# A change to a kernel

A Trainium2 kernel in raw Bass. Each change is traced through the code before it is run; then its result is given, and at the end why.

## The inputs

From the reference program:

~~~python
D_MODEL = 1024
BATCH = 1
SEQ = 512
DEPTH = 1
HG_HEADS = 4
HG_KDIM = 128
HG_VDIM = 128
HG_WIDTH = HG_HEADS * HG_KDIM
HG_CHUNK = 64
ATT_GROUPS = ((128, 1), (512, 4), (2048, 16))
ATT_HEADS_PER_GROUP = 4
ATT_HEAD_DIM = 128
N_ATT_HEADS = ATT_HEADS_PER_GROUP * len(ATT_GROUPS)
ATT_QKV_WIDTH = N_ATT_HEADS * ATT_HEAD_DIM
ATT_WIDTH = ATT_HEADS_PER_GROUP * ATT_HEAD_DIM
ATT_BLOCK = 128
ALIBI_MAX = 8.0
COL_WIDTHS = (HG_WIDTH, HG_WIDTH, HG_HEADS * HG_VDIM, HG_HEADS * HG_VDIM,
              ATT_QKV_WIDTH, ATT_QKV_WIDTH, ATT_QKV_WIDTH, D_MODEL, D_MODEL)
IN_COLS = sum(COL_WIDTHS)
D_FF = 2816
CONV_W = 3
N_MOD = 6
EPS = 1e-6
kernel_name = "hybrid_hgrn2_dilated_attn_convffn_adaln"
_drawn_inputs = setup_inputs
def setup_inputs(seed: int = 0) -> dict:
    key = jax.random.key(seed)
    ks = jax.random.split(key, 18)
    nrm = jax.random.normal
    f32 = jnp.float32
    D = D_MODEL
    return {
        "x": nrm(ks[0], (BATCH, SEQ, D), f32),
        "c": nrm(ks[1], (BATCH, D), f32),
        "w_ada": nrm(ks[2], (DEPTH, D, N_MOD * D), f32) * (0.5 * D ** -0.5),
        "b_ada": nrm(ks[3], (DEPTH, N_MOD * D), f32) * 0.01,
        "g_norm_mix": 1.0 + 0.02 * nrm(ks[4], (DEPTH, D), f32),
        "w_in": nrm(ks[5], (DEPTH, D, IN_COLS), f32) * D ** -0.5,
        "lb_logits": 0.1 * nrm(ks[6], (DEPTH + 1, HG_WIDTH), f32),
        "g_hg_norm": 1.0 + 0.02 * nrm(ks[7], (DEPTH, HG_HEADS, HG_VDIM), f32),
        "w_branch_a": nrm(ks[8], (DEPTH, HG_HEADS * HG_VDIM, D), f32) * (HG_HEADS * HG_VDIM) ** -0.5,
        "w_branch_b": nrm(ks[9], (DEPTH, ATT_WIDTH, D), f32) * ATT_WIDTH ** -0.5,
        "w_out": nrm(ks[10], (DEPTH, D, D), f32) * D ** -0.5,
        "g_norm_ffn": 1.0 + 0.02 * nrm(ks[11], (DEPTH, D), f32),
        "w_up": nrm(ks[12], (DEPTH, D, 2 * D_FF), f32) * D ** -0.5,
        "conv_w": nrm(ks[13], (DEPTH, CONV_W, D_FF), f32) * CONV_W ** -0.5,
        "conv_b": 0.01 * nrm(ks[14], (DEPTH, D_FF), f32),
        "w_down": nrm(ks[15], (DEPTH, D_FF, D), f32) * D_FF ** -0.5,
        "g_final": 1.0 + 0.02 * nrm(ks[16], (D,), f32),
    }
def setup_inputs(seed=0):
    import zlib
    import numpy as np
    out = dict(_drawn_inputs(seed))
    spreads = {}
    factors = {'b_ada': 3.143,
     'g_norm_mix': 4.412,
     'lb_logits': 8.0,
     'g_hg_norm': 7.074,
     'g_norm_ffn': 13.767,
     'conv_b': 39.059,
     'g_final': 8.287}
    for name, (base, spread) in spreads.items():
        noise = np.random.default_rng([zlib.crc32(name.encode()), seed]).standard_normal(out[name].shape)
        drawn = base * np.exp(spread * noise) if base else spread * noise
        out[name] = __import__('jax').numpy.asarray(drawn.astype(out[name].dtype))
    for name, factor in factors.items():
        out[name] = (out[name] * factor).astype(out[name].dtype)
    return out
~~~

## The kernel

This version passes the check below. Parts that the changes do not touch are left out, as marked.

~~~python
from contextlib import ExitStack
import numpy as np
import concourse.bass as bass
from concourse import mybir
F32 = mybir.dt.float32
F32R = mybir.dt.float32r
I8 = mybir.dt.int8
ALU = mybir.AluOpType
ACT = mybir.ActivationFunctionType
AX_X = mybir.AxisListType.X
P = 128
D = 1024
S = 512
KT = D // P
# ... lines 15 to 38 left out
U_UP = U_OUT + 4
# ... lines 40 to 45 left out
SLOT_DIAG = 4
SLOT_LEVEL = 6
SLOT_KDT, SLOT_UPD, SLOT_O, SLOT_SS = 12, 13, 15, 16
SLOT_STAT = U_PAIR + 3 * PAIRS + 2
# ... lines 50 to 56 stand in the diff
    _n = MOD_FIRST + sum(len(v) for v in MOD_UNITS.values())
    MOD_UNITS[_u] = tuple(range(_n, _n + (2 if _u in MOD_TWICE else 1)))
def pair(p):
    g = p // 2
# ... lines 61 to 63 left out
def plan_banks():
    uses, table, turn = [0] * 8, {}, {"gemm": 0, "small": 0, "rows": 0, "start": 0, "mod1": 0, "fourth": 0, "turn": 0}
    def use(name, pool):
        banks = {"gemm": (0, 1, 2), "small": (3, 4, 5, 6, 7), "rows": (2,), "start": (3, 4),
                 "mod1": (5,), "fourth": (7,),
# ... lines 69 to 73 left out
    use("cT", "mod1")
    use("vec", "rows")
    for k in range(KT):
        use(("xT", 0, k), "start")
    for j in range(KT // 2):
        use(("mod1", j), "mod1")
# ... lines 80 to 87 left out
    for half in range(2):
# ... lines 89 to 142 left out
BANKS = plan_banks()
# ... lines 144 to 151 left out
def layer_kernel(nc, x, c, w_ada, b_ada, g_norm_mix, w_in, lb_logits, g_hg_norm, w_branch_a, w_branch_b, w_out,
                 g_norm_ffn, w_up, conv_w, conv_b, w_down, g_final, out):
    with ExitStack() as ctx:
# ... lines 155 to 157 left out
        raw = [at(f"w_raw{i}", 120 + 8 * i, [P, 2048]) for i in range(2)]
        whi = [at(f"w_hi{i}", 136 + 8 * i, [P, 2048], F32R) for i in range(2)]
# ... lines 160 to 163 left out
        h_hi = at("h_hi", 168, [P, KT, S], F32R)
        h_lo = at("h_lo", 184, [P, KT, S], F32R)
        x_in = at("x_in", 0, [P, TT, D])
        xn_in = at("xn_in", 16, [P, TT, D])
        ada = [at(f"ada{j}", 32 + 16 * j, [P, KT, 512]) for j in range(KT // 2)]
        part = at("part", 96, [P, 2, 512])
# ... lines 170 to 221 left out
        B_ADA, G_MIX, G_FFN, G_HG, LB, N_VEC = 0, 48, 56, 64, 68, 76
        off = 200.0
        def small(name, cols, rows=P, dt=F32):
# ... lines 225 to 229 left out
        ones = small("ones", P)
# ... lines 231 to 235 left out
        vec_rows = small("vec_rows", P, N_VEC)
        conv_rows = small("conv_rows", P, 88)
# ... lines 238 to 241 left out
        csilu = small("csilu", 8)
# ... lines 243 to 261 left out
        bank = [ctx.enter_context(nc.psum_tensor(f"bank{i}", [P, 512], F32)) for i in range(8)]
        def sem(name):
            return ctx.enter_context(nc.semaphore(name))
        full = [sem(f"bank_full{b}") for b in range(8)]
        free = [sem(f"bank_free{b}") for b in range(8)]
        raw_in = [sem(f"raw_in{i}") for i in range(2)]
        hi_done = sem("hi_done")
# ... lines 269 to 275 left out
        ada_in = [[sem(f"ada_in{j}_{half}") for half in range(2)] for j in range(KT // 2)]
# ... lines 277 to 291 left out
        xn_done = [sem("xn_act"), sem("xn_dve")]
        xn2_done = [sem(f"xn_ffn_tile{t}") for t in range(TT)]
        h2_tmp_done, h2_hi_done = sem("h2_tmp_done"), sem("h2_hi_done")
# ... lines 295 to 302 stand in the diff
        f_done, logf_done = sem("f_done"), sem("logf_done")
        d1_done, e_done, z_done, p_done = sem("d1_done"), sem("e_done"), sem("z_done"), sem("p_done")
        eg_done, kdif_done, ke_done, kdec_done = sem("eg_done"), sem("kdif_done"), sem("ke_done"), sem("kdec_done")
# ... lines 306 to 320 left out
        def claim(eng, name):
            b, n = BANKS[name]
            if n:
                eng.wait_ge(free[b], n)
            return bank[b]
        def filled(ins, name):
            ins.then_inc(full[BANKS[name][0]], 1)
        def ready(eng, name):
            b, n = BANKS[name]
            eng.wait_ge(full[b], n + 1)
            return bank[b]
        def release(ins, name):
            ins.then_inc(free[BANKS[name][0]], 1)
        def evacuated(eng, name):
            b, n = BANKS[name]
            eng.wait_ge(free[b], n + 1)
        def h_part(k):
            return h_tmp[:, k % 4, :]
        HALF = [slice(0, S // 2), slice(S // 2, S)]
# ... lines 340 to 347 left out
        def cols_of(w, c0):
            return w[0][:, bass.ds(c0, 256)].rearrange("(k p) c -> p k c", p=P)
        def unit_source(u):
            if u < U_PAIR:
                return cols_of(w_in, 256 * u)
            if u < U_HG:
                p, what = divmod(u - U_PAIR, 3)
                return cols_of(w_in, (C_AQ, C_AK, C_AV)[what] + 256 * p)
            if u < U_GA:
                return cols_of(w_in, C_HG + 256 * (u - U_HG))
            if u < U_A:
                return cols_of(w_in, C_GATES + 256 * (u - U_GA))
# ... lines 360 to 362 left out
            return cols_of(w_out, 256 * (u - U_OUT))
# ... lines 364 to 367 left out
        def _(sp):
            def rows(dst, r0, src, n):
                sp.dma_start(dst[r0:r0 + n, :], src).then_inc(vec_in, 16)
            def load_unit(u, src, slot):
                sp.wait_ge(hi_done, u - 1)
                sp.wait_ge(lo_done, u - 1)
                width = src.shape[2]
                sp.dma_start(raw[slot][:, :].rearrange("p (k c) -> p k c", c=width), src).then_inc(raw_in[slot], 16)
# ... lines 376 to 398 stand in the diff
                if u == U_B + 2:
                    ready(sp, ("g", U_B - 1, 3))
                    sp.wait_ge(yblo_done, HEADS)
                    sp.dma_start(x1[:, :, :], x_tok).then_inc(x_again, 16)
                    sp.dma_start(gf_row[:, :], g_final.rearrange("(a d) -> a d", a=1).broadcast_to([P, D])).then_inc(gf_in, 16)
                if u >= 3:
                    load_unit(u, unit_source(u), u % 2)
                if u - 1 == MOD_SLOT:
                    ready(sp, ("o", HEADS - 1))
                for n in MOD_UNITS.get(u - 1, ()):
                    if n >= MOD_FIRST + 2:
                        sp.wait_ge(part_done, n - MOD_FIRST - 1)
                    sp.dma_start(ada2[n % 2][:, :, :], cols_of(w_ada, 256 * n)).then_inc(ada2_in[n % 2], 16)
            with sp.Fori(0, FT // 2) as i:
                load_unit(2 * i + U_UP, cols_of(w_up, i * 256), 0)
                load_unit(2 * i + U_UP + 1, cols_of(w_up, i * 256 + D_FF), 1)
            def down_rows(i):
                return w_down[0][bass.ds(i * 256, 256), :].rearrange("(k p) c -> p k c", p=P)
            with sp.Fori(0, FT // 4) as i:
# ... lines 418 to 420 left out
            for t in range(TT - 2):
                sp.wait_ge(y_done, t + 1)
                sp.dma_start(out_tok[:, t, :], x1[:, t, :]).then_inc(out_done, 16)
            for t, half in ((TT - 2, 1), (TT - 1, 0), (TT - 1, 1), (TT - 2, 0)):
                cols = slice(512 * half, 512 * half + 512)
                sp.wait_ge(y_last[2 * (t - TT + 2) + half], 1)
                sp.dma_start(out_tok[:, t, cols], x1[:, t, cols]).then_inc(out_done, 16)
            sp.wait_ge(out_done, 16 * (TT + 2))
        @block.gpsimd
        def _(pool):
# ... lines 431 to 440 left out
            link(pool.memset(ones[:, :], 1.0))
            link(pool.memset(mhalf[:, :], -0.5))
            pool.memset(epsc[:, :], EPS).then_inc(consts, 1)
            def inverse_root(first, n):
                cols = slice(first, first + n)
                link(pool.tensor_scalar(rstd[:, cols], ssq[:, cols], 1.0 / D, EPS, ALU.mult, ALU.add))
# ... lines 447 to 464 left out
                    pool.affine_select(out=m, in_=m, compare_op=ALU.is_ge, fill=0.0, base=half - 1,
                                       pattern=[[0, 4], [2 * half, nb], [0, half]],
                                       channel_multiplier=-1).then_inc(masks_done, 1)
# ... lines 468 to 474 stand in the diff
                                   ALU.subtract).then_inc(h2_lo_done[half][1], 1)
            def root2(t):
                pool.wait_ge(ssq_done, t + 1)
                pool.tensor_tensor(rstd[:, TT + t:TT + t + 1], ssq[:, TT + t:TT + t + 1], mhalf[:, 0:1],
                                   ALU.pow).then_inc(rstd_done, 1)
            def low_part(u, slot):
                pool.wait_ge(hi_done, u + 1)
                for i in range(4):
                    cols = slice(512 * i, 512 * i + 512)
                    ins = pool.tensor_tensor(wlo[slot][:, cols], raw[slot][:, cols], whi[slot][:, cols].bitcast(F32),
                                             ALU.subtract)
# ... lines 486 to 488 left out
            def low_share(j, u):
                cols = slice(512 * j, 512 * j + 512)
                if j < KT // 2 - 1:
                    pool.wait_ge(hi_share, 2 * j + u + 1)
                else:
                    pool.wait_ge(hi_done, u + 1)
                pool.tensor_tensor(wlo[u][:, cols], raw[u][:, cols], whi[u][:, cols].bitcast(F32),
                                   ALU.subtract).then_inc(lo_share if j < KT // 2 - 1 else lo_done, 1)
# ... lines 497 to 502 stand in the diff
            build_distances()
            for u, levels in ((3, (0,)), (4, (1, 2)), (5, (3, 4, 5))):
                low_part(u, u % 2)
# ... lines 506 to 524 left out
            def final_weight(t, cols):
                pool.wait_ge(x2_done, 2 * t + (2 if cols.stop == D else 1))
# ... lines 527 to 531 left out
            for t in range(TT - 2):
                final_weight(t, slice(0, D))
# ... lines 534 to 536 left out
                inverse_root(col, 1)
            final_weight(TT - 2, slice(512, D))
            last_root(TT - 2)
            final_weight(TT - 1, slice(0, 512))
# ... lines 541 to 558 stand in the diff
                act.wait_ge(mod1_done, j + 1)
# ... lines 560 to 566 stand in the diff
                    act.activation(h_hi[:, k, :], h_part(k), ACT.Copy).then_inc(h_hi_done, 1)
            def high_share(j, u):
                cols = slice(512 * j, 512 * j + 512)
                act.activation(whi[u][:, cols], raw[u][:, cols],
                               ACT.Copy).then_inc(hi_share if j < KT // 2 - 1 else hi_done, 1)
            act.wait_ge(consts, 1)
            act.activation(pick[:, :], ident[0:HEADS, 0:HEADS], ACT.Copy).then_inc(pick_done, 1)
# ... lines 574 to 577 left out
            act.wait_ge(rstd_done, 1)
            for t in range(TT - 1):
                act.activation(xn_in[:, t, :], x_in[:, t, :], ACT.Copy, scale=rstd[:, t:t + 1]).then_inc(xn_done[0], 1)
            for j in range(KT // 2):
# ... lines 582 to 589 stand in the diff
                    act.activation(lb[:, :], lbd[:, :], ACT.Sigmoid).then_inc(lb_done, 1)
            def small_results(u):
                if u == SLOT_DIAG:
                    act.wait_ge(f_done, HEADS)
# ... lines 594 to 603 left out
                if u == SLOT_KDT + 1:
                    b = ready(act, ("kdT", TT - 1))
                    release(act.activation(kd[:, TT - 1, :], b[:, :], ACT.Copy), ("kdT", TT - 1))
                if u == SLOT_O + 1:
                    for h in range(HEADS):
                        b = ready(act, ("o", h))
                        release(act.activation(o_sb[:, h, :], b[:, :], ACT.Copy), ("o", h))
# ... lines 611 to 635 left out
                if SLOT_BC < u <= SLOT_BC + HEADS:
                    h = u - SLOT_BC - 1
                    act.wait_ge(ybfull_done, h + 1)
                    act.activation(yb_hi[:, h, :], og[:, 0, h, :], ACT.Copy).then_inc(ybhi_done, 1)
                if u in (SLOT_ROW + 1, SLOT_ROW + 2):
# ... lines 641 to 643 left out
                    for i in range(2):
                        b = ready(act, ("row", w, i))
                        row = (g1_row, g2_row)[w]
                        release(act.activation(row[:, 512 * i:512 * i + 512], b[:, :], ACT.Copy), ("row", w, i))
# ... lines 648 to 681 left out
            def evacuate(u):
# ... lines 683 to 703 left out
                elif U_HG <= u < U_GA:
# ... lines 705 to 710 left out
                    for t in range(2):
                        h = 2 * (u - U_HG) + t
                        act.wait_ge(yfull_done, h + 1)
                        act.activation(ya_hi[:, h, :], yh[:, h, :], ACT.Copy).then_inc(yahi_done, 1)
# ... lines 715 to 721 left out
                elif U_B <= u < U_OUT:
                    if u == U_B:
                        act.wait_ge(yblo_done, HEADS)
                    for t in range(4):
                        f = 4 * (u - U_B) + t
                        act.wait_ge(mfull_done, f + 1)
                        act.activation(m_hi[:, f, :], sgb[:, f, :], ACT.Copy).then_inc(mhi_done, 1)
# ... lines 729 to 743 left out
            def high_h2(half, k):
# ... lines 745 to 750 left out
                act.activation(h_hi[:, k, HALF[half]], h2_part(half, k), ACT.Copy).then_inc(h2_hi_done, 1)
# ... lines 752 to 765 left out
            with act.Fori(0, FT // 2) as i:
                for t in range(2):
                    bk, n = BANKS[f"gate{t}"]
                    act.wait_ge(full[bk], i + (n + 1))
                    act.activation(conv[:, t, :], bank[bk][:, :], ACT.Identity,
                                   scale=CW[:, bass.ds(2 * i + (2 * FT + t), 1)],
                                   bias=CW[:, bass.ds(2 * i + (3 * FT + t), 1)]).then_inc(conv0_done, 1)
                high_part(0, 8 * (U_UP + 4) + 16 * i)
                for t in range(2):
                    bk, n = BANKS[f"gate{t}"]
                    act.wait_ge(free[bk], i + (n + 1))
                    act.activation(gelu[:, t, :], conv[:, t, :], ACT.Gelu_apprx_tanh).then_inc(gelu_done, 1)
                for t in range(2):
                    bk, n = BANKS[f"val{t}"]
                    act.wait_ge(free[bk], i + (n + 1))
                    act.activation(act_hi[:, bass.ds(2 * i + t, 1), :].rearrange("p a s -> p (a s)"), gelu[:, t, :],
                                   ACT.Copy).then_inc(ahi_done, 1)
                high_part(1, 8 * (U_UP + 4) + 16 * i)
            for u in range(U_DOWN + 2, N_UNITS):
                unit_high(u)
            def scaled_out(t, cols, landed):
                act.wait_ge(xg_done, t + 1)
                act.activation(x1[:, t, cols], xg[:, t, cols], ACT.Copy,
                               scale=rstd[:, 2 * TT + t:2 * TT + t + 1]).then_inc(landed, 1)
            def square(t, half):
                act.wait_ge(x2_done, 2 * t + half + 1)
                cols = slice(512 * half, 512 * half + 512)
                act.activation(squares[:, t, cols], x1[:, t, cols], ACT.Square,
                               accum_out=ssp[:, 2 * t + half:2 * t + half + 1]).then_inc(sq_done, 1)
            for t in range(TT):
                square(t, 0)
                if t == TT - 1:
                    act.wait_ge(rstd_done, 2 + TT + t - 1)
                    scaled_out(t - 1, slice(512, D), y_last[1])
                square(t, 1)
                if 0 < t < TT - 1:
                    act.wait_ge(rstd_done, 2 + TT + t - 1)
                    scaled_out(t - 1, slice(0, D), y_done)
            act.wait_ge(rstd_done, 2 + TT + TT - 1)
            scaled_out(TT - 1, slice(0, 512), y_last[2])
        @block.tensor
        def _(pe):
            def mm(o, lhsT, rhs, start=True, stop=True, **kw):
                return pe.matmul(o, lhsT, rhs, start=start, stop=stop, **kw)
# ... lines 810 to 813 left out
            b = claim(pe, "cT")
            filled(transpose(b[:, 0:KT], c_rows[:, :]), "cT")
            def vector_rows():
                pe.wait_ge(vec_in, 16 * 7)
                b = claim(pe, "vec")
                transpose(b[:, 0:N_VEC], vec_rows[:, :])
                filled(transpose(b[:, N_VEC:N_VEC + 88], conv_rows[:, :]), "vec")
            def modulation(b, col, n, sums):
                pe.wait_ge(part_done, n - MOD_FIRST + 1)
# ... lines 823 to 842 stand in the diff
                if k == 0:
                    pe.wait_ge(xn_done[0], TT - 1)
                    pe.wait_ge(xn_done[1], 1)
                for t in range(TT):
                    ins = transpose(b[:, t * P:(t + 1) * P], xn_in[:, t, k * P:(k + 1) * P])
                filled(ins, ("xT", 0, k))
            def unit_parts(u, slot, width):
                pe.wait_ge(lo_done, u + 1)
                return [w[slot][:, :].rearrange("p (k c) -> p k c", c=width) for w in (whi, wlo)]
            def three_passes(o, lhs, rhs, k, last_k, start=None, skip=False):
                for i, (a, bb) in enumerate(((0, 0), (0, 1), (1, 0))):
                    ins = mm(o, lhs[a], rhs[bb], start=(k == 0 and i == 0) if start is None else start and i == 0,
                             stop=k == last_k and i == 2, skip_group_check=skip)
                return ins
            def feature_tile(o, parts, c0, acts, kts=KT):
                for k in range(kts):
                    ins = three_passes(o, [w[:, k, c0:c0 + P] for w in parts], [a[:, k, :] for a in acts], k, kts - 1)
                return ins
            def token_tile(o, parts, acts, tokens, kts=range(KT)):
                for k in kts:
                    if acts[0] is m_hi:
                        pe.wait_ge(mlo_done, k + 1)
                    ins = three_passes(o, [tokens(a[:, k, :]) for a in acts], [w[:, k, :] for w in parts], k, KT - 1)
# ... lines 866 to 868 left out
            def turned(half):
                for j in range(KT // 2):
                    b = claim(pe, ("xT2", half, j))
# ... lines 872 to 876 left out
                    filled(ins, ("xT2", half, j))
            def first_two_tiles(u, width):
                slot = 2 if u == 2 else u % 2
                hi, lo = (w[slot][:, :].rearrange("p (k c) -> p k c", c=width) for w in (whi, wlo))
                tokens_out = tiles_of(u) == 4 and u < U_A
                a_hi, a_lo = (h_hi, h_lo) if u < U_A else (ya_hi, ya_lo) if u < U_B else (yb_hi, yb_lo)
                kts = KT if u < U_A else HEADS
                pe.wait_ge(hi_done, u + 1)
# ... lines 885 to 888 left out
                def one_pass(t, k, w, a, start, stop):
                    tile, o = slice(t * P, (t + 1) * P), bank[BANKS["g", u, t][0]]
                    if tokens_out:
                        return mm(o[:, 0:256], a[:, k, tile], w[:, k, :], start, stop, skip_group_check=True)
                    return mm(o[:, :], w[:, k, tile], a[:, k, :], start, stop, skip_group_check=True)
                for t in range(2):
                    claim(pe, ("g", u, t))
# ... lines 896 to 903 left out
            def products(u):
# ... lines 905 to 911 left out
                parts = unit_parts(u, 2 if u == 2 else u % 2, width)
# ... lines 913 to 948 left out
            def small(u):
# ... lines 950 to 976 left out
                if u in (SLOT_UPD, SLOT_UPD + 1):
                    for c in (range(4) if u == SLOT_UPD else range(4, NCHUNK - 1)):
                        t, rows = c // 2, slice(64 * (c % 2), 64 * (c % 2) + 64)
# ... lines 980 to 984 left out
                if u == SLOT_O:
# ... lines 986 to 990 left out
                    for h in range(HEADS):
                        b = claim(pe, ("o", h))
                        for t in range(TT):
                            tok = slice(t * P, (t + 1) * P)
                            mm(b[:, tok], hv[:, t, h * P:(h + 1) * P], scT[:, h, tok], start=t == 0, stop=False,
                               skip_group_check=True)
# ... lines 997 to 1007 left out
                for p in range(PAIRS):
# ... lines 1009 to 1023 left out
                    if u == s + 1:
                        for hh in range(2):
# ... lines 1026 to 1028 left out
                            for n in range(n_blocks):
                                j, col = block_bank(p, n)
                                ins = transpose(bb[j][:, col:col + P], prob[:, hh, n * P:(n + 1) * P])
                                if n == n_blocks - 1 or block_bank(p, n + 1)[0] != j:
                                    filled(ins, ("T", p, hh, j))
                    if u == s + 2:
# ... lines 1035 to 1040 left out
                        for hh in range(2):
                            b = claim(pe, ("O", p, hh))
# ... lines 1043 to 1045 left out
                            for n, (q, k) in enumerate(blocks):
                                first = n == 0 or blocks[n - 1][0] != q
                                last = n == len(blocks) - 1 or blocks[n + 1][0] != q
                                ins = mm(b[:, q * P:(q + 1) * P], va[:, k, hh * P:(hh + 1) * P],
                                         probT[:, hh, n * P:(n + 1) * P], first, last)
                            filled(ins, ("O", p, hh))
                if u in (SLOT_STAT, SLOT_STAT + 1):
                    name, src = (("mT", nmax), ("sT", ssum))[u - SLOT_STAT]
                    for g in range(NG):
                        b = claim(pe, (name, g))
# ... lines 1056 to 1058 left out
                        filled(ins, (name, g))
                if SLOT_BC <= u < SLOT_BC + HEADS:
# ... lines 1061 to 1063 left out
                    for g in range(NG):
                        b = claim(pe, ("bc", h, g))
                        rows = pick[:, h:h + 1].broadcast_to([HEADS, P])
                        mm(b[:, :], rows, wg_hi[:, g, :], stop=False)
                        filled(mm(b[:, :], rows, wg_lo[:, g, :], start=False), ("bc", h, g))
                if u in (SLOT_ROW, SLOT_ROW + 1):
                    w = u - SLOT_ROW
                    pe.wait_ge(gp_done, 1)
                    for i in range(2):
                        b = claim(pe, ("row", w, i))
# ... lines 1074 to 1076 left out
                        filled(ins, ("row", w, i))
                if u in MOD_UNITS:
                    b = claim(pe, ("mod2", u))
                    for i, n in enumerate(MOD_UNITS[u]):
                        ins = modulation(b, 2 * i, n, part2[n % 4])
                    filled(ins, ("mod2", u))
            def growing_products(j, u):
                if j < KT // 2 - 1:
                    pe.wait_ge(lo_share, 2 * j + u + 1)
# ... lines 1086 to 1106 stand in the diff
                    growing_products(j - 1, 1)
# ... lines 1108 to 1114 stand in the diff
                if u >= 2:
                    products(u)
                small(u)
            def two_banks(name):
                return [BANKS[f"{name}{t}"] for t in range(2)]
            def up_step(bks, parts, k, cols, last):
                for t, (bk, _) in enumerate(bks):
                    ins = three_passes(bank[bk][:, cols], [a[:, k, t * P:(t + 1) * P] for a in parts],
                                       [a[:, k, cols] for a in (h_hi, h_lo)], k, KT - 1, skip=True)
                    if k == KT - 1 and last:
                        ins.then_inc(full[bk], 1)
            def up_tiles(name, half, i):
                parts = unit_parts(2 * i + U_UP + half, half, 256)
                for bk, n in two_banks(name):
                    pe.wait_ge(free[bk], i + n)
                for k in range(KT):
                    up_step(two_banks(name), parts, k, slice(0, S), True)
            def first_values():
                hi, lo = (w[1][:, :].rearrange("p (k c) -> p k c", c=256) for w in (whi, wlo))
                pe.wait_ge(hi_done, U_UP + 2)
                for bk, n in two_banks("val"):
                    pe.wait_ge(free[bk], n)
                for k in range(KT):
                    for t, (bk, _) in enumerate(two_banks("val")):
                        for a in (h_hi, h_lo):
                            mm(bank[bk][:, :], hi[:, k, t * P:(t + 1) * P], a[:, k, :], k == 0 and a is h_hi, False,
                               skip_group_check=True)
                pe.wait_ge(lo_done, U_UP + 2)
                for t, (bk, _) in enumerate(two_banks("val")):
                    for k in range(KT):
                        ins = mm(bank[bk][:, :], lo[:, k, t * P:(t + 1) * P], h_hi[:, k, :], False, k == KT - 1,
                                 skip_group_check=True)
                    ins.then_inc(full[bk], 1)
            parts = unit_parts(U_UP, 0, 256)
            for bk, n in two_banks("gate"):
                pe.wait_ge(free[bk], n)
            for half in range(2):
                for k in range(KT):
                    h2_low_wait(pe, half, k)
                    up_step(two_banks("gate"), parts, k, HALF[half], half == 1)
# ... lines 1155 to 1160 left out
            for i in range(FT // 2):
                u = U_DOWN + i
                parts = unit_parts(u, u % 2, 1024)
                pe.wait_ge(alo_done, 2 * i + 2)
                for t in range(TT):
                    tok = slice(t * P, (t + 1) * P)
                    for half in range(2):
                        if i == 0:
                            claim(pe, ("y", t, half))
                        for kk in range(2):
                            k = 2 * i + kk
                            ins = three_passes(bank[2 * t + half][:, :], [a[:, k, tok] for a in (act_hi, act_lo)],
                                               [w[:, kk, half * 512:half * 512 + 512] for w in parts], k, FT - 1)
                        if i == FT // 2 - 1:
                            filled(ins, ("y", t, half))
# ... lines 1176 to 1178 left out
        def _(dve):
# ... lines 1180 to 1187 left out
            release(tt(csilu[:, :], csig[:, :], b[:, 0:KT], ALU.mult), "cT")
            evacuated(dve, "cT")
            n_part = [0, 0]
            def partial_sums(unit, sums):
                for k in range(KT):
                    dst = sums if k % 2 == 0 else unit[:, 1, :]
                    sc = csilu[:, k:k + 1]
# ... lines 1195 to 1198 left out
                        ins = ts(dst, unit[:, k, :], sc, None, ALU.mult)
                    ins.then_inc(part_chain[k % 2], 1)
                    n_part[k % 2] += 1
                for i in range(2):
# ... lines 1203 to 1227 stand in the diff
                tt(mod[:, cols], b[:, 0:2], vec[:, B_ADA + 2 * j:B_ADA + 2 * j + 2], ALU.add)
                release(tt(mod[:, scales], b[:, 2:4], vec[:, B_ADA + KT + 2 * j:B_ADA + KT + 2 * j + 2], ALU.add), ("mod1", j))
                evacuated(dve, ("mod1", j))
                stt(a1[:, cols], mod[:, scales], 1.0, vec[:, G_MIX + 2 * j:G_MIX + 2 * j + 2], ALU.add,
# ... lines 1232 to 1238 stand in the diff
                   ALU.subtract).then_inc(h2_lo_done[half][0], 1)
            dve.wait_ge(rstd_done, 1)
            t = TT - 1
            dve.wait_ge(x_in_s[t], 16)
            ts(xn_in[:, t, :], x_in[:, t, :], rstd[:, t:t + 1], None, ALU.mult).then_inc(xn_done[1], 1)
            for j in range(KT // 2):
                pair_sums(j)
                if j == 0:
                    b = ready(dve, "vec")
# ... lines 1248 to 1258 stand in the diff
                b = ready(dve, ("xT2", half, k // 2))
                if k >= 4:
                    h2_low_wait(dve, half, k - 4)
# ... lines 1262 to 1267 left out
            def small_results(u):
# ... lines 1269 to 1275 left out
                if u - 1 in MOD_UNITS:
                    units = MOD_UNITS[u - 1]
                    b = ready(dve, ("mod2", u - 1))
                    cols = slice(2 * units[0], 2 * units[-1] + 2)
                    release(tt(mod[:, cols], b[:, 0:2 * len(units)], vec[:, cols], ALU.add), ("mod2", u - 1))
                if u == max(MOD_UNITS) + 1:
                    for v in MOD_UNITS:
                        evacuated(dve, ("mod2", v))
                    stt(a2[:, :], mod[:, 32:40], 1.0, vec[:, G_FFN:G_FFN + 8], ALU.add, ALU.mult)
# ... lines 1285 to 1294 left out
                if u == SLOT_KDT:
# ... lines 1296 to 1299 left out
                    tt(dc, pc[:, :, CHUNK - 1:CHUNK].broadcast_to([P, HEADS * NCHUNK, CHUNK]), pc, ALU.subtract).then_inc(kdif_done, 1)
# ... lines 1301 to 1355 left out
            def level_factors(j):
# ... lines 1357 to 1364 left out
                tt(v["d"][:, :, 0, :], total, v["p"][:, :, 0, :], ALU.subtract).then_inc(d1_done, 1)
# ... lines 1366 to 1417 left out
            def group_weights():
# ... lines 1419 to 1436 left out
                tt(wg_lo[:, :, :], m_row[:, :, :], wg_hi[:, :, :].bitcast(F32), ALU.subtract).then_inc(crow_done, 1)
            def merge_groups(h):
# ... lines 1439 to 1446 left out
                tt(yb_lo[:, h, :], og[:, 0, h, :], yb_hi[:, h, :].bitcast(F32), ALU.subtract).then_inc(yblo_done, 1)
            def evacuate(u):
# ... lines 1449 to 1484 left out
                elif u < U_GA:
# ... lines 1486 to 1492 left out
                    for t in range(2):
                        h = 2 * (u - U_HG) + t
                        dve.wait_ge(yahi_done, h + 1)
                        tt(ya_lo[:, h, :], yh[:, h, :], ya_hi[:, h, :].bitcast(F32), ALU.subtract).then_inc(yalo_done, 1)
# ... lines 1497 to 1505 left out
                elif U_B <= u < U_OUT:
                    for t in range(4):
# ... lines 1508 to 1513 left out
                        tt(m_lo[:, f, :], sgb[:, f, :], m_hi[:, f, :].bitcast(F32), ALU.subtract).then_inc(mlo_done, 1)
# ... lines 1515 to 1581 left out
            with dve.Fori(0, FT // 2) as i:
# ... lines 1583 to 1592 left out
                for t in range(2):
# ... lines 1594 to 1596 left out
                    tt(gelu[:, t, :], gelu[:, t, :], bank[bk][:, :], ALU.mult).then_inc(free[bk], 1)
                for t in range(2):
# ... lines 1599 to 1601 left out
                    tt(lo, gelu[:, t, :], hi.bitcast(F32), ALU.subtract).then_inc(alo_done, 1)
# ... lines 1603 to 1646 left out
~~~

## The check

Each version is built for the chip and then run in the instruction-level simulator with its race detector on. The run must end, and the outputs must be finite and agree with the reference within bounds. A version can fail by a data race, a semaphore race, a deadlock, NaN or inf, wrong values, a read of memory that it has not written, or a refusal by the build. The simulator fills memory that was never written with NaN and refuses most reads of bytes that still belong to an earlier tile.

## Change 1, to the kernel above

~~~diff
--- before.py
+++ after.py
@@ -50,7 +50,6 @@
 SLOT_BC = SLOT_STAT + 3
 SLOT_ROW = U_A
 MOD_FIRST = 8
-PE_SLICES = (0, 2, 0, 0)
 MOD_SLOT, MOD_TWICE = 17, (19, 20, 22, 23, 26)
 MOD_UNITS = {}
 for _u in range(MOD_SLOT, MOD_SLOT + 11):
@@ -295,8 +294,7 @@
         h2_lo_done = [[sem(f"h2_lo_{eng}_half{half}") for eng in ("dve", "pool")] for half in range(2)]
         mean3_done = sem("mean3_done")
         h_hi_done = sem("h_hi_done")
-        h_lo_done = [sem("h_lo_even"), sem("h_lo_odd")]
-        h_lo_last = sem("h_lo_last")
+        h_lo_done = [sem(f"h_lo{k}") for k in range(KT)]
         ssp_done = sem("ssp_done")
         ssq_done = sem("ssq_done")
         sig_done = sem("sig_done")
@@ -376,23 +374,32 @@
             sp.dma_start(c_rows[:, :], c.rearrange("b (k p) -> (b k) p", p=P)).then_inc(c_in, 16)
             for t in range(TT):
                 sp.dma_start(x_in[:, t, :], x_tok[:, t, :]).then_inc(x_in_s[t], 16)
-            for j in range(KT // 2):
-                for half in range(2):
-                    ks = slice(4 * half, 4 * half + 4)
-                    for i in range(2):
-                        sp.dma_start(ada[j][:, ks, 256 * i:256 * i + 256],
-                                     cols_of(w_ada, D * i + 256 * j)[:, ks, :]).then_inc(ada_in[j][half], 16)
-                if j == 0:
-                    rows(vec_rows, B_ADA, b_ada.rearrange("l (k p) -> (l k) p", p=P), 48)
-                    rows(vec_rows, G_MIX, g_norm_mix.rearrange("l (k p) -> (l k) p", p=P), 8)
-                    rows(vec_rows, G_FFN, g_norm_ffn.rearrange("l (k p) -> (l k) p", p=P), 8)
-                    rows(vec_rows, G_HG, g_hg_norm.rearrange("l h p -> (l h) p"), 4)
-                    rows(vec_rows, LB, lb_logits.rearrange("l (k p) -> (l k) p", p=P), 8)
-                    rows(conv_rows, 0, conv_w.rearrange("l j (k p) -> (l j k) p", p=P), 66)
-                    rows(conv_rows, 66, conv_b.rearrange("l (k p) -> (l k) p", p=P), 22)
+            def ada_half(j, half):
+                ks = slice(4 * half, 4 * half + 4)
+                for i in range(2):
+                    sp.dma_start(ada[j][:, ks, 256 * i:256 * i + 256],
+                                 cols_of(w_ada, D * i + 256 * j)[:, ks, :]).then_inc(ada_in[j][half], 16)
+            def first_shares(j):
                 for u in range(2):
                     sp.dma_start(raw[u][:, 512 * j:512 * j + 512].rearrange("p (k c) -> p k c", c=256),
                                  unit_source(u)[:, 2 * j:2 * j + 2, :]).then_inc(share_in[j], 16)
+            for half in range(2):
+                ada_half(0, half)
+            rows(vec_rows, B_ADA, b_ada.rearrange("l (k p) -> (l k) p", p=P), 48)
+            rows(vec_rows, G_MIX, g_norm_mix.rearrange("l (k p) -> (l k) p", p=P), 8)
+            rows(vec_rows, G_FFN, g_norm_ffn.rearrange("l (k p) -> (l k) p", p=P), 8)
+            rows(vec_rows, G_HG, g_hg_norm.rearrange("l h p -> (l h) p"), 4)
+            rows(vec_rows, LB, lb_logits.rearrange("l (k p) -> (l k) p", p=P), 8)
+            rows(conv_rows, 0, conv_w.rearrange("l j (k p) -> (l j k) p", p=P), 66)
+            rows(conv_rows, 66, conv_b.rearrange("l (k p) -> (l k) p", p=P), 22)
+            first_shares(0)
+            for half in range(2):
+                ada_half(1, half)
+            for j in range(2, KT // 2):
+                ada_half(j, 0)
+                first_shares(j - 1)
+                ada_half(j, 1)
+            first_shares(KT // 2 - 1)
             ready(sp, ("mod1", 1))
             sp.dma_start(raw[2][:, :].rearrange("p (k c) -> p k c", c=256), unit_source(2)).then_inc(raw_in[0], 16)
             for u in range(U_UP):
@@ -468,7 +475,7 @@
             def low_h(k):
                 pool.wait_ge(h_hi_done, k + 1)
                 pool.tensor_tensor(h_lo[:, k, :], h_part(k), h_hi[:, k, :].bitcast(F32),
-                                   ALU.subtract).then_inc(h_lo_done[1], 1)
+                                   ALU.subtract).then_inc(h_lo_done[k], 1)
             def low_h2(half, k):
                 pool.wait_ge(h2_hi_done, half * KT + k + 1)
                 pool.tensor_tensor(h_lo[:, k, HALF[half]], h2_part(half, k), h_hi[:, k, HALF[half]].bitcast(F32),
@@ -497,6 +504,8 @@
             for j in range(KT // 2):
                 low_share(j, 0)
                 low_share(j, 1)
+                if 0 < j < KT // 2 - 1:
+                    low_h(2 * j)
                 if j < KT // 2 - 1:
                     low_h(2 * j + 1)
             low_part(2, 2)
@@ -541,18 +550,15 @@
             last_root(TT - 1)
         @block.scalar
         def _(act):
-            def high_part(slot, landed, bufs=None):
-                bufs = slot if bufs is None else bufs
+            def high_part(slot, landed):
                 act.wait_ge(raw_in[slot], landed - 16)
-                act.activation(whi[bufs][:, :], raw[bufs][:, :], ACT.Copy).then_inc(hi_done, 1)
+                act.activation(whi[slot][:, :], raw[slot][:, :], ACT.Copy).then_inc(hi_done, 1)
             def unit_high(u):
                 if u > U_DOWN + 1:
                     act.wait_ge(down_used, u - 1 - U_DOWN)
-                elif u == 2:
-                    ready(act, ("mod1", 2))
                 elif u > 2:
                     ready(act, ("g", u - 2, tiles_of(u - 2) - 1))
-                high_part(u % 2, 16 * (u // 2 + 1), 2 if u == 2 else None)
+                high_part(u % 2, 16 * (u // 2 + 1))
             b = ready(act, "cT")
             act.activation(csig[:, :], b[:, 0:KT], ACT.Sigmoid).then_inc(csig_done, 1)
             def first_h(j):
@@ -560,7 +566,7 @@
                 for k in (2 * j, 2 * j + 1):
                     b = ready(act, ("xT", 0, k))
                     if k >= 4:
-                        act.wait_ge(h_lo_done[k % 2], (k - 4) // 2 + 1)
+                        act.wait_ge(h_lo_done[k - 4], 1)
                     release(act.activation(h_part(k), b[:, :], ACT.Identity, scale=a1[:, k:k + 1],
                                            bias=mod[:, k:k + 1]), ("xT", 0, k))
                     evacuated(act, ("xT", 0, k))
@@ -582,8 +588,6 @@
                 act.wait_ge(share_in[j], 16 * 2)
                 high_share(j, 0)
                 high_share(j, 1)
-                if j == KT // 2 - 1:
-                    unit_high(2)
                 first_h(j)
                 if j == 0:
                     act.wait_ge(lbd_done, 1)
@@ -823,20 +827,11 @@
                 for t in range(2):
                     ins = mm(b[:, col + t:col + t + 1], sums[:, t * P:(t + 1) * P], ones[:, 0:1])
                 return ins
-            def own_slices(j):
+            def first_modulation(j):
                 b = claim(pe, ("mod1", j))
-                for k in range(PE_SLICES[j]):
-                    if k == 0:
-                        pe.wait_ge(ada_in[j][0], 16 * 2)
-                    for t in range(4):
-                        mm(b[:, t:t + 1], ada[j][:, k, t * P:(t + 1) * P], csilu[:, k:k + 1], k == 0 and t == 0, False,
-                           skip_group_check=True)
-            def first_modulation(j):
-                b = bank[BANKS["mod1", j][0]]
                 pe.wait_ge(pair_done, j + 1)
                 for t in range(4):
-                    ins = mm(b[:, t:t + 1], part[:, j % 2, t * P:(t + 1) * P], ones[:, 0:1], not PE_SLICES[j] and t == 0,
-                             True, skip_group_check=True)
+                    ins = mm(b[:, t:t + 1], part[:, j % 2, t * P:(t + 1) * P], ones[:, 0:1])
                 filled(ins, ("mod1", j))
             def transposed_x(k):
                 b = claim(pe, ("xT", 0, k))
@@ -1086,21 +1081,25 @@
                 else:
                     pe.wait_ge(lo_done, u + 1)
                 parts = [w[u][:, :].rearrange("p (k c) -> p k c", c=256) for w in (whi, wlo)]
-                for t in range(2):
-                    b = claim(pe, ("g", u, t)) if j == 0 else bank[BANKS["g", u, t][0]]
-                    for k in (2 * j, 2 * j + 1):
-                        if t == 0 and k == KT - 1:
-                            pe.wait_ge(h_lo_last, 1)
-                        elif t == 0:
-                            pe.wait_ge(h_lo_done[k % 2], k // 2 + 1)
-                        ins = three_passes(b[:, :], [w[:, k, t * P:(t + 1) * P] for w in parts],
-                                           [a[:, k, :] for a in (h_hi, h_lo)], k, KT - 1, skip=True)
-                    if j == KT // 2 - 1:
-                        filled(ins, ("g", u, t))
+                if j == 0:
+                    for t in range(2):
+                        claim(pe, ("g", u, t))
+                def both_tiles(k, w, a, stop):
+                    for t in range(2):
+                        o = bank[BANKS["g", u, t][0]]
+                        ins = mm(o[:, :], w[:, k, t * P:(t + 1) * P], a[:, k, :], k == 0 and w is parts[0] and a is h_hi, stop,
+                                 skip_group_check=True)
+                        if stop:
+                            filled(ins, ("g", u, t))
+                for k in (2 * j, 2 * j + 1):
+                    pe.wait_ge(h_hi_done, k + 1)
+                    both_tiles(k, parts[0], h_hi, False)
+                    both_tiles(k, parts[1], h_hi, False)
+                    pe.wait_ge(h_lo_done[k], 1)
+                    both_tiles(k, parts[0], h_lo, k == KT - 1)
             for k in range(2):
                 transposed_x(k)
             vector_rows()
-            own_slices(0)
             for j in range(KT // 2):
                 first_modulation(j)
                 if j:
@@ -1108,7 +1107,6 @@
                 if j < KT // 2 - 1:
                     for k in (2 * j + 2, 2 * j + 3):
                         transposed_x(k)
-                    own_slices(j + 1)
                 growing_products(j, 0)
             growing_products(KT // 2 - 1, 1)
             for u in range(U_UP):
@@ -1203,25 +1201,25 @@
                     dve.wait_ge(part_chain[i], n_part[i])
                 tt(sums, sums, unit[:, 1, :], ALU.add).then_inc(part_done, 1)
             def pair_sums(j):
-                acc, own = bank[6][:, :], PE_SLICES[j]
+                acc = bank[6][:, :]
                 if j:
                     dve.wait_ge(pair_done, j)
                 if j >= 2:
                     ready(dve, ("mod1", j - 2))
-                for k in range(own, KT):
-                    if k == own or k == 4:
+                for k in range(KT):
+                    if k % 4 == 0:
                         dve.wait_ge(ada_in[j][k // 4], 16 * 2)
                     sc = csilu[:, k:k + 1]
-                    if k == own:
+                    if k == 0:
                         link(ts(acc, ada[j][:, k, :], sc, None, ALU.mult))
                     elif k < KT - 1:
                         link(stt(acc, ada[j][:, k, :], sc, acc, ALU.mult, ALU.add))
                     else:
                         stt(part[:, j % 2, :], ada[j][:, k, :], sc, acc, ALU.mult, ALU.add).then_inc(pair_done, 1)
-                    if j and k == own + 1:
+                    if j == 1 and k == 1:
+                        low_h(0)
+                    if j > 1 and k == 1:
                         modulated(j - 1)
-                    if j and k == own + 3:
-                        low_h(2 * j - 2)
             def modulated(j):
                 b = ready(dve, ("mod1", j))
                 cols, scales = slice(2 * j, 2 * j + 2), slice(KT + 2 * j, KT + 2 * j + 2)
@@ -1232,7 +1230,7 @@
                     ALU.mult).then_inc(mod1_done, 1)
             def low_h(k):
                 dve.wait_ge(h_hi_done, k + 1)
-                tt(h_lo[:, k, :], h_part(k), h_hi[:, k, :].bitcast(F32), ALU.subtract).then_inc(h_lo_done[k % 2], 1)
+                tt(h_lo[:, k, :], h_part(k), h_hi[:, k, :].bitcast(F32), ALU.subtract).then_inc(h_lo_done[k], 1)
             def low_h2(half, k):
                 dve.wait_ge(h2_hi_done, half * KT + k + 1)
                 tt(h_lo[:, k, HALF[half]], h2_part(half, k), h_hi[:, k, HALF[half]].bitcast(F32),
@@ -1248,11 +1246,13 @@
                     link(dve.tensor_copy(vec[:, :], b[:, 0:N_VEC]))
                     release(dve.tensor_copy(convc[:, :], b[:, N_VEC:N_VEC + 88]), "vec")
                     tt(lbd[:, :], vec[:, LB:LB + 4], vec[:, LB + 4:LB + 8], ALU.subtract).then_inc(lbd_done, 1)
+                    modulated(0)
             modulated(KT // 2 - 1)
-            low_h(KT - 2)
-            k = KT - 1
-            dve.wait_ge(h_hi_done, k + 1)
-            tt(h_lo[:, k, :], h_part(k), h_hi[:, k, :].bitcast(F32), ALU.subtract).then_inc(h_lo_last, 1)
+            for k in (KT - 2, KT - 1):
+                low_h(k)
+            ready(dve, ("mod1", 2))
+            dve.wait_ge(raw_in[0], 16)
+            dve.tensor_copy(whi[2][:, :], raw[2][:, :]).then_inc(hi_done, 1)
             dve.wait_ge(lb_done, 1)
             link(ts(oml[:, :], lb[:, :], -1.0, 1.0, ALU.mult, ALU.add))
             def make_h2(half, k):
~~~

### Trace

1. Hunks, in order.
   - `PE_SLICES` goes.
   - `h_lo_done` becomes eight semaphores, and `h_lo_last` goes.
   - SP reorders the `ada` and share loads.
   - Pool `low_h` increments `h_lo_done[k]`, and Pool takes extra k = 2 and 4.
   - ACT `high_part` loses `bufs`; `unit_high` loses its u == 2 branch; `first_h` waits on `h_lo_done[k - 4]`; the call `unit_high(2)` goes.
   - PE: `own_slices` goes, `first_modulation` claims its own bank, and `growing_products` is reordered over two banks.
   - DVE: `pair_sums` covers all k; `low_h(0)` moves to k == 1 of j == 1; `modulated(0)` moves after the vec block; the tail does `low_h(6)`, `low_h(7)` and then `dve.tensor_copy(whi[2][:, :], raw[2][:, :]).then_inc(hi_done, 1)`.

2. `h_lo_done`: does each k have exactly one producer?
   - DVE does k = 0 in `pair_sums(1)` and 6, 7 in the tail.
   - Pool does 1 (j=0), 2, 3 (j=1) and 4, 5 (j=2).
   - All eight are covered once, so `>= 1` is unambiguous. The total semaphore count cannot be formed from the printed lines; growth is five.

3. `h_tmp` has four slots. ACT writes k=4 into slot 0 after `h_lo_done[0]`, and k=7 into slot 3 after `h_lo_done[3]`. The other reader, the `h_hi` copy, is on ACT, with `evacuated` and in-order execution between; its completion precedes h_lo of the same k through `h_hi_done`. Closed by `act.wait_ge(h_lo_done[k - 4], 1)`.

4. SP loads: `ada_half` adds 2 × 16 = 32 to each `ada_in[j][half]`, and DVE waits `16 * 2` at k = 0 and 4. `first_shares(j)` adds 32 to `share_in[j]`, and ACT waits 32. Every j from 0 to 3 is issued once: 0; then 1 and 2 inside the loop; 3 last. The SP loads before `ready(sp, ("mod1", 1))` hold no wait, so the new order cannot block.

5. Deadlock, first trips.
   - DVE `pair_sums(0)` gives `pair_done` 1. PE transposes x 0 and 1, does vec, then `first_modulation(0)`. DVE copies vec and then runs `modulated(0)`, giving `mod1_done` 1.
   - ACT `first_h(0)` follows and `h_hi_done` reaches 2. DVE in `pair_sums(1)` at k=1 does `low_h(0)`, which needs only 1. Pool does `low_h(1)`. PE `growing_products(0, 0)` proceeds.
   - `first_modulation(1)` claims bank 5 after the release by `modulated(0)` and needs `pair_done` 2, which is met.

6. Middle and last trips.
   - `pair_sums(2)` at k=1 runs `modulated(1)`, needing mod1 1, already issued on PE before `growing_products(0, 1)`. ACT then does h 2 and 3, and Pool their low parts.
   - `pair_sums(3)` runs `modulated(2)`. The last `modulated(3)` lets ACT do h 6 and 7.
   - DVE `low_h(6)` and `low_h(7)` feed `growing_products(3, 0)` and `(3, 1)`. No cycle appears.

7. PSUM groups in `growing_products`: start is set only for k == 0 with `parts[0]` and `h_hi`, once per bank; stop comes at k = 7 with `h_lo`. The tiles of one u are given separate names, each claimed once at j == 0. The bank table is left out, but the names and counts claimed are unchanged. The first write per bank clears its bits; the Trainium skill's PSUM page advises one such start on the first matmul issued in a bank × quadrant, and that holds. All three products are kept: hi·hi, lo·hi, hi·lo.

8. `first_modulation`: four single matmuls in columns 0 to 3, each start and stop. A later start clears bits, not data, so the earlier columns survive. `part` slot j % 2 is reused in `pair_sums(j)` only after `ready(dve, ("mod1", j - 2))`.

9. `vec` inside `modulated(0)`: the vec copy is wrapped in `link`, whose body is left out but which chains DVE results elsewhere; the convc copy and the lbd subtraction also stand between. `acc` is restarted after `pair_done` j, the increment on its last reader.

10. The new copy: `raw[2]` is loaded with `raw_in[0]` += 16 and DVE waits 16. The next increment of `raw_in[0]` is unit 4's, behind `hi_done` 3 and `lo_done` 3. The operands are SBUF to SBUF on VectorE, an ordinary copy. The last `pair_sums` precede it on DVE, and `modulated(3)` has waited for mod1 3, so the last printed `part` reader of that chain is done.

11. `hi_done` now has two producers. Before, ACT incremented it for units 0, 1, 2, 3 in one in-order queue. Now ACT gives units 0 and 1 (`high_share` at j = 3), DVE gives unit 2, and ACT gives unit 3 (`high_part(1, 32)`). Can DVE's come before ACT's first two? DVE has waited `h_hi_done` 8, which ACT reaches after `high_share(3, 1)`. That side is ordered.

12. Can ACT's unit 3 come before DVE's unit 2?
   - Unit 3 needs `ready(act, ("g", 1, 1))` and `raw_in[1] >= 16`.
   - The load needs `sp.wait_ge(hi_done, u - 1)` = 2 and `lo_done` 2, which Pool gives from units 0 and 1 alone.
   - g 1 1 is filled by `growing_products(3, 1)`, needing `h_lo_done[7]`, which DVE gives one instruction before the copy, not after it.
   - PE reaches `products(2)` only later, so its wait on unit 2 does not precede that fill.
   - Nothing printed orders unit 3's increment after the copy.

13. Consumers: Pool `low_part(2, 2)` does `pool.wait_ge(hi_done, u + 1)`, a wait for 3. ACT's 1, 2 and unit 3 can make 3 while DVE's copy still runs, as can 1, 2 and DVE. Pool would then subtract a `whi[2]` not yet written. PE `pe.wait_ge(hi_done, u + 1)` in `first_two_tiles(2)` has the same exposure, and so has SP's wait for unit 4. Typical timing favours DVE: its copy starts right after `low_h(7)`, while PE still has unit 0's and unit 1's last matmuls to run. Timing is not an order.

14. Could a left-out line order them? ACT's unit loop and the bodies of `evacuate(0)` and `evacuate(1)` are not printed. The printed `f_done` wait is at `SLOT_DIAG` 4, in a later slot. No printed ACT wait before unit 3 depends on work after the copy.

15. Weighing. Values, banks and liveness hold on the expected schedule. The one open fault is `hi_done` at 3, which two unordered increments can meet. A data race on `whi[2]` would be its consequence only on a slow copy. The forecast is a semaphore race reported on `hi_done`; the remaining doubt is an ordering wait in the left-out ACT lines.

Verdict before the run: it fails with a semaphore race (chance of passing: 24 in 100).

### Result

The version failed with a semaphore race.

~~~text
SemaphoreRace: Activation (I-733) increments semaphore 118:hi_done from 3 to 4 and is not ordered after SP (I-202)'s wait for it >= 3, which can be met by DVE (I-5936) (incremented it to 3) and also by this update: on hardware the wait may pass after either.
~~~

## Trying a fix

Steps 12 and 13 found it: ACT's I-733 is likely unit 3's increment of `hi_done`, 3 to 4; DVE's I-5936 is the `whi[2]` copy's; SP's I-202 is likely unit 4's wait for 3. ACT must follow the copy, so one wait before unit 3 covers every consumer.

~~~diff
--- before.py
+++ after.py
@@ -559,4 +559,6 @@
                 elif u > 2:
                     ready(act, ("g", u - 2, tiles_of(u - 2) - 1))
+                if u == 3:
+                    act.wait_ge(hi_done, 3)
                 high_part(u % 2, 16 * (u // 2 + 1))
             b = ready(act, "cT")
~~~

Count 3 then needs ACT's two shares and DVE's copy, and ACT's increment to 4 comes after all three, so waits for 3 on SP, Pool and PE become unambiguous. The new wait could deadlock only if the copy needed ACT beyond `first_h(3)`; its printed waits, `mod1` 2 and `raw_in[0]` 16, do not. No semaphore or space is added. A later fault hidden by the first is the remaining doubt. Chance of passing: 87 in 100.

The patched version passed the check.

The pass confirms that the one added wait removes the reported race and brings no deadlock or wrong value in the simulator; the patched version was not run on a chip. It cures the fault: ACT's unit 3 must follow DVE's copy, the order that the count needs. It gives up the overlap of those two. Giving the copy its own semaphore, awaited by unit 2's consumers, is another place to mend; the later waits on `hi_done` would then have to count one fewer.

## Why change 1 failed

The rule comes from how a wait for at least a count works: an increment that the wait did not count is safe when it is ordered after the wait, or after the increments that the wait counted; here ACT's was neither. In the passing kernel `unit_high(2)` stood on ACT, so one in-order engine made every early increment.

A chip could be harmed: `low_part(2, 2)` on Pool would read `whi[2]` unwritten if ACT's update came first.

The trace in hindsight. Steps 12 and 13 decided it, and they hold. Step 14 rested on left-out ACT lines (`evacuate`, the unit loop); the result settles that they hold no ordering wait. Step 13's PE exposure for unit 2 rested on an unprinted call of `first_two_tiles(2)`, and step 9's order of the `vec` copy before `modulated(0)` on the unprinted body of `link`.

To carry over. When one increment of a counting semaphore moves to another engine, check that the old engine's next increment is ordered after the moved one, or after every wait that counts the moved one but not that next one; otherwise such a wait, where the increments are equal, can be met by either.
